# A change to a kernel

A Trainium2 kernel in Tile for eight cores. Each change is traced through the code before it is run; then its result is given, and at the end why.

## The inputs

From the reference program:

~~~python
D_MODEL = 1024
BATCH = 1
SEQ = 1024
DEPTH = 2
CHUNK = 64
EPS = 1e-6
D_CONV = D_MODEL // 2
N_CONV_GROUPS = 4
CONV_WIDTH = 31
D_POOL = D_MODEL // 2
POOL_WINDOWS = (2, 4, 8, 16)
N_POOL_GROUPS = len(POOL_WINDOWS)
POOL_GROUP = D_POOL // N_POOL_GROUPS
HG_HEADS = 8
HG_DK = D_MODEL // HG_HEADS
HG_DV = HG_DK
D_HG = HG_HEADS * HG_DK
D_FF = -(-8 * D_MODEL // (3 * 256)) * 256
N_EVEN = (DEPTH + 1) // 2
N_ODD = DEPTH // 2
kernel_name = "hybrid_conformer_pool_hgrn2_trunk"
_drawn_inputs = setup_float32
def setup_float32(seed: int = 0) -> dict:
    key = jax.random.key(0)
    ks = jax.random.split(key, 20)
    nrm = lambda k, shape, s: jax.random.normal(k, shape, jnp.float32) * s
    gain = lambda k, shape: 1.0 + 0.05 * jax.random.normal(k, shape, jnp.float32)
    d_in0 = 2 * D_CONV + D_POOL
    return {
        "x": jax.random.normal(ks[0], (BATCH, SEQ, D_MODEL), jnp.float32),
        "norm_mix_g": gain(ks[1], (DEPTH, D_MODEL)),
        "norm_ffn_g": gain(ks[2], (DEPTH, D_MODEL)),
        "final_g": gain(ks[3], (D_MODEL,)),
        "cp_w_in": nrm(ks[4], (N_EVEN, D_MODEL, d_in0), D_MODEL ** -0.5),
        "cp_dw_w": nrm(ks[5], (N_EVEN, CONV_WIDTH, D_CONV), CONV_WIDTH ** -0.5),
        "cp_dw_b": nrm(ks[6], (N_EVEN, D_CONV), 0.01),
        "cp_ln_g": gain(ks[7], (N_EVEN, D_CONV)),
        "cp_ln_b": nrm(ks[8], (N_EVEN, D_CONV), 0.01),
        "cp_pool_w": nrm(ks[9], (N_EVEN, N_POOL_GROUPS, POOL_GROUP, POOL_GROUP), POOL_GROUP ** -0.5),
        "cp_pool_scale": gain(ks[10], (N_EVEN, D_POOL)),
        "cp_w_out": nrm(ks[11], (N_EVEN, D_CONV + D_POOL, D_MODEL), (D_CONV + D_POOL) ** -0.5),
        "hg_w_in": nrm(ks[12], (N_ODD, D_MODEL, 4 * D_HG), D_MODEL ** -0.5),
        "hg_lb_logits": nrm(ks[13], (DEPTH, D_HG), 0.1),
        "hg_gn_g": gain(ks[14], (N_ODD, D_HG)),
        "hg_w_out": nrm(ks[15], (N_ODD, D_HG, D_MODEL), D_HG ** -0.5),
        "ffn_w1": nrm(ks[16], (DEPTH, D_MODEL, D_FF), D_MODEL ** -0.5),
        "ffn_w3": nrm(ks[17], (DEPTH, D_MODEL, D_FF), D_MODEL ** -0.5),
        "ffn_w2": nrm(ks[18], (DEPTH, D_FF, D_MODEL), D_FF ** -0.5),
    }
def setup_float32(seed=0):
    import zlib
    import numpy as np
    out = dict(_drawn_inputs(seed))
    spreads = {}
    factors = {'cp_dw_b': 4.37, 'cp_ln_b': 8.0, 'hg_gn_g': 2.713}
    for name, (base, spread) in spreads.items():
        noise = np.random.default_rng([zlib.crc32(name.encode()), seed]).standard_normal(out[name].shape)
        drawn = base * np.exp(spread * noise) if base else spread * noise
        out[name] = __import__('jax').numpy.asarray(drawn.astype(out[name].dtype))
    for name, factor in factors.items():
        out[name] = (out[name] * factor).astype(out[name].dtype)
    return out
def setup_inputs():
    return {k: jnp.asarray(v).astype(jnp.bfloat16) for k, v in setup_float32(0).items()}
~~~

## The kernel

This version passes the check below. Parts that the changes do not touch are left out, as marked.

~~~python
import numpy as np
import ml_dtypes
import concourse.bass as bass
from concourse import mybir
from concourse.libnrt import PhysicalAddress, get_dma_mask_from_physical
from concourse.replica_groups import logical_to_physical_core_id
BF = mybir.dt.bfloat16
F32 = mybir.dt.float32
U8 = mybir.dt.uint8
ALU = mybir.AluOpType
ACTF = mybir.ActivationFunctionType
ET = mybir.EngineType
G8 = [list(range(8))]
T = 256
HALO = 32
TH = T + HALO
EPS = 1e-6
NLEV = 7
def input_shard_spec():
    return {
        "hg_w_out": (None, "hbm", None),
        "ffn_w1": (None, None, "hbm"),
        "ffn_w3": (None, None, "hbm"),
        "ffn_w2": (None, "hbm", None),
        "cp_dw_w": (None, None, "hbm"),
        "cp_dw_b": (None, "hbm"),
        "cp_ln_g": (None, "hbm"),
        "cp_ln_b": (None, "hbm"),
        "cp_pool_w": (None, "hbm", None, None),
        "cp_pool_scale": (None, "hbm"),
        "hg_lb_logits": (None, "hbm"),
        "hg_gn_g": (None, "hbm"),
    }
def _tables():
    ident = np.eye(128, dtype=np.float32).astype(ml_dtypes.bfloat16)
    lm = np.zeros((128, NLEV, 64), np.uint8)
    for l in range(NLEV):
# ... lines 38 to 41 left out
    tab = np.zeros((8, 8 + 4 * 17), np.float32)
    for pid in range(8):
        s, h = pid // 2, pid % 2
        tab[pid, 0] = 1.0 if s > 0 else 0.0
        for j in range(3):
            tab[pid, 1 + j] = 1.0 if j < s else 0.0
            tab[pid, 4 + j] = 0.0 if j < s else 1.0
        inv = tab[pid, 8:].reshape(2, 2, 17)
        t = np.arange(16) + T * s
        wins = ((2, 4), (8, 16))
        for a in range(2):
            for b in range(2):
                w = wins[a][b]
                inv[a, b, 0] = 1.0 / w if a == h else 0.0
                inv[a, b, 1:] = w / np.minimum(t + 1, w)
    return ident, lm, tab
def bc(ap, shape):
    return ap.to_broadcast(list(shape))
def kernel(tc, ins, outs):
    nc = tc.nc
    out = outs[0]
    identN, lmN, flagsN = _tables()
    identD = nc.inline_tensor(identN, name="identc")
    lmD = nc.inline_tensor(lmN, name="lmaskc")
    flagsD = nc.inline_tensor(flagsN, name="flagsc")
    psp = nc.sync.partition_id()
    s_sp = nc.sync.snap(psp // 2)
    h_sp = nc.sync.snap(psp % 2)
    def mm(o, l, r, start, stop):
        nc.tensor.matmul(o, l, r, start=start, stop=stop, skip_group_check=True)
    with (
        tc.sbuf_pool(name="pers", bufs=1) as P,
        tc.psum_pool(name="ps", bufs=8) as PS,
    ):
        def psum(dt=F32, shape=(128, 512)):
            return PS.tile(list(shape), dt, name="ps", tag="ps")
        ident = P.tile([128, 128], BF, name="ident")
        halfid = P.tile([128, 128], BF, name="halfid")
        ones = P.tile([128, 128], BF, name="ones")
        pmask = P.tile([128, 2, 64], BF, name="pmask")
        lmask = P.tile([128, NLEV, 64], U8, name="lmask")
        flags = P.tile([128, 76], F32, name="flags")
        vec = P.tile([128, 114], F32, name="vec")
        h = [P.tile([128, T], F32, name=f"h{i}") for i in range(8)]
        hb = [P.tile([128, T], BF, name=f"hb{i}") for i in range(8)]
        sq = [P.tile([128, T], BF, name=f"sq{i}") for i in range(8)]
        rstd = P.tile([128, T], F32, name="rstd")
        partT = P.tile([128, 8, T], BF, name="partT")
        recv = [P.tile([128, 8, T], BF, name=f"recv{j}") for j in range(3)]
        gT = [P.tile([128, T], BF, name=f"gT{i}") for i in range(11)]
        stS = P.tile([128, 4], F32, name="stS")
        stR = P.tile([128, 4], F32, name="stR")
        lst = P.tile([128, 520], BF, name="lst")
        lrv = P.tile([128, 3, 520], BF, name="lrv")
        def ffn_weights(l):
            d = {}
            for nm, src in (("w1", ins["ffn_w1"]), ("w3", ins["ffn_w3"])):
                v = src[l].rearrange("(k p) f -> p k f", p=128)
                d[nm + "a"] = P.tile([128, 8, 640], BF, name=f"{nm}a_{l}", tag=nm + "a")
                d[nm + "b"] = P.tile([128, 8, 768], BF, name=f"{nm}b_{l}", tag=nm + "b")
                d[nm + "v"] = v
            return d
        def ffn_down_weights(d, l):
            v = ins["ffn_w2"][l].rearrange("(k p) f -> p k f", p=128)
            d["w2a"] = P.tile([128, 11, 512], BF, name=f"w2a_{l}", tag="w2a")
            d["w2b"] = P.tile([128, 11, 512], BF, name=f"w2b_{l}", tag="w2b")
            d["w2v"] = v
        def gate_dma(dst, src, anchor):
            i = nc.sync.dma_start(out=dst, in_=src)
            if anchor is not None:
                tc.add_manual_dep(i.ins, anchor.ins.name, mybir.DependencyInfo(mybir.DependencyClass.Sync, mybir.DependencyReason.DATA), reason="pace")
        def load_up(d, part_, anchor, names=("w1", "w3")):
            for nm in names:
                lo, hi = (0, 640) if part_ == "a" else (640, 1408)
                gate_dma(d[nm + part_][:], d[nm + "v"][:, :, lo:hi], anchor)
        def load_down(d, anchor):
            gate_dma(d["w2a"][:], d["w2v"][:, :, 0:512], anchor)
            gate_dma(d["w2b"][:], d["w2v"][:, :, 512:1024], anchor)
        tick = P.tile([128, 4], BF, name="tick")
        tock = P.tile([128, 8, 4], BF, name="tock")
        if True:
            semi = [0]
            def nsem():
                semi[0] += 1
                return cc.sems[semi[0] - 1]
            def send_sib(dst, src, lsem):
                sem = nsem()
                for arm in tc.SwitchCoreId([ET.Pool], n=128):
                    me = arm.pa.phys
                    to = me ^ 1
                    pa = PhysicalAddress.from_phys(to)
                    mask = get_dma_mask_from_physical(me, to)
                    cc.remote_dma(dst, src, remote_sem=sem, pid=pa.pnc, routing_id=pa.rid, dma_engine_mask=mask, local_sem=lsem)
                cc.wait_inc(sem, 16, acquire=[dst])
            def sent(lsem, n, src):
                cc.wait_inc(lsem, 16 * n, acquire_for_writing=[src], block_collective=True)
            def send_state():
                sem, ls = nsem(), nsem()
                for arm in tc.SwitchCoreId([ET.Pool], n=512):
                    me = int(arm) % 128
                    rank = arm.logical % 8
                    phys = [logical_to_physical_core_id(arm.logical - rank + r, arm.node_id_4) for r in range(8)]
                    for r in range(rank + 2, 8, 2):
                        pa = PhysicalAddress.from_phys(phys[r], node_id=arm.node_id_4)
                        mask = get_dma_mask_from_physical(me, phys[r])
                        cc.remote_dma(lrv[:, rank // 2, :], lst[:], remote_sem=sem, pid=pa.pnc, routing_id=pa.rid, dma_engine_mask=mask, local_sem=ls)
                    got = sum(get_dma_mask_from_physical(phys[r], me).bit_count() for r in range(rank % 2, rank, 2))
                    if got:
                        cc.wait_inc(sem, got, acquire=[lrv[:]])
                return ls
            def state_sent(ls):
                for arm in tc.SwitchCoreId([ET.Pool], n=512):
                    me = int(arm) % 128
                    rank = arm.logical % 8
                    phys = [logical_to_physical_core_id(arm.logical - rank + r, arm.node_id_4) for r in range(8)]
                    n = sum(get_dma_mask_from_physical(me, phys[r]).bit_count() for r in range(rank + 2, 8, 2))
                    if n:
                        cc.wait_inc(ls, n, acquire_for_writing=[lst[:]], block_collective=True)
            M0cm = tc.sbuf_pool(name="m0", bufs=1)
            M0 = M0cm.__enter__()
            xin = ins["x"][0]
            xm = [M0.tile([128, 1024], BF, name=f"xm{t}") for t in range(2)]
            xh = M0.tile([HALO, 1024], BF, name="xh")
            cwi = [[M0.tile([128, 4, 256], BF, name=f"cwi{j}{a}") for a in range(2)] for j in range(3)]
            wv = ins["cp_w_in"][0].rearrange("(a k p) (j g f) -> j a g p k f", p=128, j=3, g=2, k=4)
            vr1 = M0.tile([94, 128], BF, name="vr1")
            vr2 = M0.tile([20, 128], BF, name="vr2")
            start = tc.manual_schedule(engines={ET.PE, ET.DVE, ET.Activation})
            start.__enter__()
            dumm = P.tile([128, 1], F32, name="dumm")
            warm = M0.tile([128, 512], BF, name="warm")
            mhalf = P.tile([128, 1], F32, name="mhalf")
            nc.vector.memset(dumm[:], 0.0)
            nc.vector.memset(warm[:], 0.0)
            nc.vector.memset(mhalf[:], -0.5)
            epsk = P.tile([128, 1], F32, name="epsk")
            eps1 = P.tile([128, 1], F32, name="eps1")
            nc.vector.memset(epsk[:], 1024.0 * EPS)
            nc.vector.memset(eps1[:], EPS)
            nc.vector.memset(ones[:], 1.0)
            nc.scalar.dma_start(out=ident[:], in_=identD[:, :])
            nc.scalar.activation(dumm[:], dumm[:], ACTF.Sqrt)
            xv = xin.rearrange("(s t p) d -> s p t d", t=2, p=128)
            nc.sync.dma_start(out=xm[0][:], in_=xv[bass.ds(s_sp, 1), :, 0].squeeze(0))
            pact = nc.scalar.partition_id()
            s_act = nc.scalar.snap(pact // 2)
            nc.scalar.dma_start(out=xm[1][:], in_=xv[bass.ds(s_act, 1), :, 1].squeeze(0))
            nc.scalar.dma_start(out=flags[:], in_=flagsD[bass.ds(pact, 1), :].to_broadcast([128, 76]))
            hblk = nc.sync.snap((s_sp * 8 + 31) % 32)
            nc.sync.dma_start(out=xh[:], in_=xin.rearrange("(b p) d -> b p d", p=HALO)[bass.ds(hblk, 1)].squeeze(0))
            for b in range(2):
                nc.gpsimd.dma_start(out=vr1[32 + 31 * b:63 + 31 * b, :], in_=ins["cp_dw_w"][0][:, 128 * b:128 * b + 128])
            nc.gpsimd.dma_start(out=vr1[0:16, :], in_=ins["norm_mix_g"].rearrange("l (k p) -> (l k) p", p=128))
            nc.gpsimd.dma_start(out=vr1[16:32, :], in_=ins["norm_ffn_g"].rearrange("l (k p) -> (l k) p", p=128))
            for j in (1, 0, 2):
                for a in range(2):
                    nc.sync.dma_start(out=cwi[j][a][:], in_=wv[j, a, bass.ds(h_sp, 1)].squeeze(0))
            pdve = nc.vector.partition_id()
            h_dve = nc.vector.snap(pdve % 2)
            for r, nm in ((0, "cp_dw_b"), (2, "cp_ln_g"), (4, "cp_ln_b"), (6, "cp_pool_scale")):
                nc.gpsimd.dma_start(out=vr2[r:r + 2, :], in_=ins[nm].rearrange("o (c q) -> (o c) q", q=128))
            nc.gpsimd.dma_start(out=vr2[8:16, :], in_=ins["hg_lb_logits"].rearrange("l (c q) -> (l c) q", q=128))
            nc.gpsimd.dma_start(out=vr2[16:20, :], in_=ins["hg_gn_g"].rearrange("o (c q) -> (o c) q", q=128))
            pw = M0.tile([128, 2, 128], BF, name="pw")
            nc.gpsimd.dma_start(out=pw[:], in_=ins["cp_pool_w"][0].rearrange("g c d -> c g d"))
            nc.gpsimd.dma_start(out=lmask[:], in_=lmD[:, :, :])
            cwo = M0.tile([128, 4, 1024], BF, name="cwo")
            for half in (1, 0):
                nc.sync.dma_start(out=cwo[:, 2 * half:2 * half + 2, :], in_=ins["cp_w_out"][0].rearrange("(a g k p) d -> a g p k d", a=2, g=2, p=128)[half, bass.ds(h_sp, 1)].squeeze(0))
            W0 = ffn_weights(0)
            ffn_down_weights(W0, 0)
            load_up(W0, "a", None)
            ident32 = P.tile([128, 128], F32, name="ident32")
            wps = psum()
            for _ in range(10):
                mm(wps[:], warm[:, 0:128], warm[:], True, True)
            def rpow(dst, src, scale, eps):
                n = dst.shape[1]
                nc.vector.tensor_scalar(out=dst, in0=src, scalar1=scale, scalar2=eps, op0=ALU.mult, op1=ALU.add)
                nc.gpsimd.tensor_tensor(out=dst, in0=dst, in1=bc(mhalf[0:dst.shape[0], :], (dst.shape[0], n)), op=ALU.pow)
            def spread(o, col):
                n = col.shape[0]
                mm(o, bc(col, (n, 128)), ident32[0:n, 0:n], True, True)
            xn = [M0.tile([128, 1024], BF, name=f"xn{t}") for t in range(3)]
            xss = [M0.tile([128, 1], F32, name=f"xss{t}") for t in range(3)]
            hb0 = M0.tile([128, 8, TH], BF, name="hb0")
# ... lines 228 to 230 left out
            diag = [M0.tile([128, 31, 128], BF, name=f"diag{b}") for b in range(2)]
            wdw = M0.tile([128, 62], BF, name="wdw")
            dleft = [[(0, j) for j in range(31)] + [(1, j) for j in range(31)]]
            dleft = dleft[0]
            def diag_act(n):
                for _ in range(min(n, len(dleft))):
                    b, j = dleft.pop(0)
                    nc.scalar.activation(diag[b][:, j, :], ident[:], ACTF.Copy, scale=vec[:, 32 + 31 * b + j:33 + 31 * b + j])
            def diag_dve(n):
                n = min([n, len(dleft)] + [sum(1 for q in dleft if q[0] == dleft[0][0])] if dleft else [0])
                if n:
                    b, j = dleft[0]
                    del dleft[:n]
                    c = 31 * b + j
                    nc.vector.tensor_tensor(out=diag[b][:, j:j + n, :], in0=bc(ident[:].unsqueeze(1), (128, n, 128)), in1=bc(wdw[:, c:c + n].unsqueeze(2), (128, n, 128)), op=ALU.mult)
            xs2 = M0.tile([128, 6], F32, name="xs2")
            dgx = [M0.tile([128, 128], BF, name=f"dgx{t}") for t in range(3)]
            def stat_sq(t):
                nc.scalar.activation(xn[t][:, 0:512], xsrc[t][:, 0:512], ACTF.Square, accum_out=xs2[:, 2 * t:2 * t + 1])
                nc.vector.scalar_tensor_tensor(out=xn[t][:, 512:1024], in0=xsrc[t][:, 512:1024], scalar=1.0, in1=xsrc[t][:, 512:1024], op0=ALU.mult, op1=ALU.mult, accum_out=xs2[:, 2 * t + 1:2 * t + 2])
            def stat_add(t):
                nc.vector.tensor_scalar(out=xs2[:, 2 * t + 1:2 * t + 2], in0=xs2[:, 2 * t + 1:2 * t + 2], scalar1=1.0 / 1024, scalar2=EPS, op0=ALU.mult, op1=ALU.add)
                nc.scalar.activation(xss[t][:], xs2[:, 2 * t:2 * t + 1], ACTF.Sqrt, scale=1.0 / 1024, bias=xs2[:, 2 * t + 1:2 * t + 2])
            def stat_halo():
                nc.scalar.activation(xn[2][0:HALO, :], xh[:], ACTF.Square, accum_out=xs2[0:HALO, 4:5])
                nc.scalar.activation(xss[2][0:HALO, :], xs2[0:HALO, 4:5], ACTF.Sqrt, scale=1.0 / 1024, bias=eps1[0:HALO, :])
            def stat_diag(t):
                n = xnum[t]
                nc.vector.reciprocal(xss[t][0:n, :], xss[t][0:n, :])
                if t == 2:
                    nc.vector.tensor_scalar(out=dgx[t][0:n, 0:n], in0=ident[0:n, 0:n], scalar1=xss[t][0:n, :], scalar2=flags[0:n, 0:1], op0=ALU.mult, op1=ALU.mult)
                else:
                    nc.vector.tensor_scalar(out=dgx[t][:], in0=ident[:], scalar1=xss[t][:], scalar2=None, op0=ALU.mult)
            def xtrans(t):
                n = xnum[t]
                r = []
                for a in range(1 if t == 2 else 2):
                    pt = psum()
                    for k in range(8 if t == 2 else 4):
                        kk_ = 4 * a + k
                        mm(pt[:, k * n:(k + 1) * n], xsrc[t][0:n, kk_ * 128:(kk_ + 1) * 128], dgx[t][0:n, 0:n], True, True)
                    r.append(pt)
                return r
            def xscale(t, pts):
                n = xnum[t]
                w = xoff[t]
                for a, pt in enumerate(pts):
                    m = 8 // len(pts)
                    if a == 1 and t == 1:
                        for k in range(m):
                            nc.scalar.activation(hb0[:, m + k, w:w + n], pt[:, k * n:(k + 1) * n], ACTF.Copy, scale=vec[:, m + k:m + k + 1])
                    else:
                        nc.vector.tensor_tensor(out=hb0[:, m * a:m * a + m, w:w + n], in0=pt[:, 0:m * n].rearrange("p (k t) -> p k t", t=n), in1=bc(vec[:, m * a:m * a + m].unsqueeze(2), (128, m, n)), op=ALU.mult)
            vps = psum(BF, (128, 1024))
            nc.tensor.transpose(vps[:, 0:94], vr1[:], ident[0:94, 0:94])
            for _ in range(2):
                mm(wps[:], warm[:, 0:128], warm[:], True, True)
            stat_sq(0)
            stat_add(0)
            stat_sq(1)
            stat_diag(0)
            xp0 = xtrans(0)
            stat_add(1)
            nc.vector.tensor_copy(vec[:, 0:94], vps[:, 0:94])
            stat_halo()
            stat_diag(1)
            xp1 = xtrans(1)
            nc.gpsimd.memset(lrv[:], 0.0)
            nc.gpsimd.memset(tick[:], 0.0)
            shared = [r[:] for r in recv] + [stR[:], lrv[:], tock[:]]
            cc1 = tc.collective(replica_groups=G8, shared_outs=shared, sems=28)
            cc = cc1.__enter__()
            xscale(0, xp0)
            zps = {}
            def zmm(js, lo, hi):
                for j in js:
                    if j not in zps:
                        zps[j] = psum()
                    for k in range(8):
                        mm(zps[j][:, lo:hi], cwi[j // 2][k // 4][:, k % 4, (j % 2) * 128:(j % 2) * 128 + 128], hb0[:, k, lo:hi], k == 0, k == 7)
            zmm((2, 3), HALO, HALO + 128)
            xscale(1, xp1)
            stat_diag(2)
            xp2 = xtrans(2)
            xscale(2, xp2)
            zmm((2, 3), HALO + 128, TH)
            zmm((2, 3), 0, HALO)
            wdwc = nc.vector.tensor_copy(wdw[:], vps[:, 32:94])
            load_up(W0, "b", wdwc, ("w1",))
            nc.vector.tensor_scalar(out=vec[:, 8:32], in0=vec[:, 8:32], scalar1=32.0, scalar2=None, op0=ALU.mult)
            nc.scalar.activation(dumm[:], dumm[:], ACTF.Tanh)
            idp = ident[:].rearrange("p (b two) -> p b two", two=2)
            nc.vector.tensor_copy(pmask[:, 0], idp[:, :, 0])
            nc.vector.tensor_tensor(out=pmask[:, 1], in0=idp[:, :, 0], in1=idp[:, :, 1], op=ALU.add)
            rtok = P.tile([128, 2], F32, name="rtok")
            qeps = P.tile([128, 4], F32, name="qeps")
            rden = P.tile([128, 2], F32, name="rden")
            def rms_k(st, k, fast=False):
                for t in range(2):
                    mm(st[:, t:t + 1], sq[k][:, 128 * t:128 * t + 128], ones[:, 0:1], k == 0 and t == 0, k == 7)
                if k == 7 and fast:
                    nc.scalar.activation(rden[:], st[:, 0:2], ACTF.Sqrt, bias=epsk[:])
                    nc.scalar.activation(dumm[:], dumm[:], ACTF.Silu)
                    nc.vector.reciprocal(rtok[:], rden[:])
                    for a in range(2):
                        nc.gpsimd.tensor_tensor(out=qeps[:, 2 * a:2 * a + 2], in0=rden[:], in1=rden[:], op=ALU.mult)
                    nc.gpsimd.tensor_scalar(out=qeps[:], in0=qeps[:], scalar1=128.0 * EPS, scalar2=None, op0=ALU.mult)
                elif k == 7:
                    rpow(rtok[:], st[:, 0:2], 1.0, 1024.0 * EPS)
            def rms_spread(fast=False):
                sb = psum()
                for t in range(2):
                    spread(sb[:, 128 * t:128 * t + 128], rtok[:, t:t + 1])
                (nc.vector.tensor_copy if fast else nc.scalar.copy)(rstd[:], sb[:, 0:T])
            zmm((0, 1, 4, 5), 0, TH)
            av = M0.tile([128, 2, TH], BF, name="av")
            gg = M0.tile([128, 2, TH], F32, name="gg")
            uu = M0.tile([128, 2, TH], F32, name="uu")
# ... lines 349 to 369 left out
            lb = P.tile([128, 4], F32, name="lb")
            oml = P.tile([128, 4], F32, name="oml")
            fa = P.tile([128, 4], F32, name="fa")
# ... lines 373 to 377 left out
            noml = P.tile([128, 4], F32, name="noml")
            nc.vector.tensor_scalar(out=noml[:], in0=oml[:], scalar1=-1.0, scalar2=None, op0=ALU.mult)
            kb0 = P.tile([128, 4], F32, name="kb0")
            nc.vector.tensor_scalar(out=kb0[:], in0=fa[:], scalar1=-1.0, scalar2=1.0, op0=ALU.mult, op1=ALU.add)
            cps = [psum(), psum()]
            ac = M0.tile([128, 2, T], BF, name="ac")
            ac2 = M0.tile([128, 2, T], BF, name="ac2")
            def conv(b):
                for j in range(31):
                    mm(cps[b][:, 0:T], diag[b][:, j, :], av[:, b, 2 + j:2 + j + T], j == 0, j == 30)
                nc.scalar.activation(ac[:, b], cps[b][:, 0:T], ACTF.Identity, scale=0.5, bias=vec[:, 94 + b:95 + b])
                nc.scalar.activation(ac2[:, b], cps[b][:, 0:T], ACTF.Square, scale=0.5, bias=vec[:, 94 + b:95 + b])
            conv(0)
            acc = M0.tile([128, 2, T], F32, name="pa0")
            ww = [uu]
            for i, sh in enumerate((1, 2, 4, 8)):
                dst = M0.tile([128, 2, TH], F32, name=f"win{i}")
# ... lines 395 to 398 left out
            dd = M0.tile([128, 2, T], BF, name="dd")
            inv4 = flags[:, 8:76].rearrange("p (a b n) -> p a b n", a=2, b=2)
            for b in range(2):
                w0, w1 = ww[1 + b], ww[3 + b]
                for a, w_ in enumerate((w0, w1)):
                    nc.vector.tensor_tensor(out=w_[:, b, HALO:HALO + 16], in0=w_[:, b, HALO:HALO + 16], in1=inv4[:, a, b, 1:17], op=ALU.mult)
                nc.vector.scalar_tensor_tensor(out=acc[:, b], in0=w0[:, b, HALO:TH], scalar=inv4[:, 0, b, 0:1], in1=uu[:, b, HALO:TH], op0=ALU.mult, op1=ALU.subtract)
                nc.vector.scalar_tensor_tensor(out=dd[:, b], in0=w1[:, b, HALO:TH], scalar=inv4[:, 1, b, 0:1], in1=acc[:, b], op0=ALU.mult, op1=ALU.add)
            conv(1)
            pps = psum()
            pT = M0.tile([128, 2, T], BF, name="pT")
            for b in range(2):
                mm(pps[:, b * T:(b + 1) * T], pw[:, b], dd[:, b], True, True)
            sps = psum()
            for t in range(2):
                for q_, src in enumerate((ac, ac2)):
                    for b in range(2):
                        c = 2 * q_ + t
                        mm(sps[:, c:c + 1], src[:, b, 128 * t:128 * t + 128], ones[:, 0:1], b == 0, b == 1)
            nc.vector.tensor_copy(stS[:], sps[:, 0:4])
            lsem = nsem()
            send_sib(stR[:], stS[:], lsem)
            sent(lsem, 1, stS[:])
            for b in range(2):
                nc.scalar.activation(pT[:, b], pps[:, b * T:(b + 1) * T], ACTF.Copy, scale=vec[:, 100 + b:101 + b])
            cops = [psum() for _ in range(5)]
            KMAP = {0: (0, 0), 1: (1, 0), 2: (2, 0), 3: (2, 1), 4: (3, 0), 5: (3, 1), 6: (4, 0), 7: (4, 1)}
            def pool_out(i):
                for n_, kb in enumerate((2, 3)):
                    for k in sorted(KMAP):
                        if KMAP[k][0] == i:
                            a = KMAP[k][1]
                            mm(cops[i][:, a * T:(a + 1) * T], cwo[:, kb, k * 128:(k + 1) * 128], pT[:, kb % 2], n_ == 0 and a == 0, False)
            mu = M0.tile([128, 2], F32, name="mu")
            rs = M0.tile([128, 2], F32, name="rs")
            aT = M0.tile([128, 2, T], BF, name="aT")
            tt = M0.tile([128, 2, T], F32, name="tt")
            lnadd = nc.vector.tensor_tensor(out=stS[:], in0=stS[:], in1=stR[:], op=ALU.add)
            load_up(W0, "b", lnadd, ("w3",))
            nc.vector.tensor_scalar(out=mu[:], in0=stS[:, 0:2], scalar1=1.0 / 512, scalar2=None, op0=ALU.mult)
# ... lines 439 to 465 left out
            def after(i, anchor, why):
                tc.add_manual_dep(i.ins, anchor.ins.name, mybir.DependencyInfo(mybir.DependencyClass.Sync, mybir.DependencyReason.DATA), reason=why)
# ... lines 468 to 472 left out
                def view(k):
                    ps, o = banks[k]
                    return ps[:, o:o + T]
                def first(pc):
                    mms(pc, banks)
                    k0, k1 = pc[0], pc[-1] + 1
                    ps, o = banks[k0]
                    nc.scalar.copy(partT[:, k0:k1, :], ps[:, o:o + (k1 - k0) * T].rearrange("p (a t) -> p a t", a=k1 - k0))
                    send_sib(rv[:, k0:k1, :], partT[:, k0:k1, :], lsem)
                    nsent[0] += 1
                    if nsent[0] == len(pieces):
                        sent(lsem, len(pieces), partT[:])
                def resid(pc):
                    for k in pc:
                        nc.vector.tensor_tensor(out=h[k][:], in0=view(k), in1=res(k), op=ALU.add)
                def second(pc):
                    for k in pc:
                        last_add[0] = nc.vector.tensor_tensor(out=h[k][:], in0=h[k][:] if res else view(k), in1=rv[:, k, :], op=ALU.add)
                        sc = vec[:, gcol + k:gcol + k + 1]
                        if k % 2 == 0 or k == 1:
                            nc.vector.tensor_scalar(out=hb[k][:], in0=h[k][:], scalar1=sc, scalar2=None, op0=ALU.mult)
                        else:
                            nc.scalar.activation(hb[k][:], h[k][:], ACTF.Copy, scale=sc)
                        nc.scalar.square(sq[k][:], h[k][:])
                def addx(pc):
                    for k in pc:
                        for t in range(2):
                            mm(view(k)[:, 128 * t:128 * t + 128], xm[t][:, k * 128:(k + 1) * 128], ident[:], False, False)
# ... lines 501 to 507 left out
            def order(text):
                return [(c[0], int(c[1])) for c in text.split()]
# ... lines 510 to 514 left out
            def cp_out(pc, banks):
                for k in pc:
                    banks[k] = (cops[KMAP[k][0]], KMAP[k][1] * T)
                for kb in (0, 1):
                    for k in pc:
                        i, a = KMAP[k]
                        mm(cops[i][:, a * T:(a + 1) * T], cwo[:, kb, k * 128:(k + 1) * 128], aT[:, kb], False, kb == 1)
# ... lines 522 to 525 left out
            H = Hcm.__enter__()
            hwv = ins["hg_w_in"][0].rearrange("(k p) (j g f) -> j g p k f", p=128, j=4, g=2)
            hw = {}
            for nm, j in (("f", 1), ("q", 0)):
                hw[nm] = H.tile([128, 8, 512], BF, name="hw" + nm, tag={"f": "hwfg", "q": "hwq"}[nm])
                gate_dma(hw[nm][:], hwv[j, bass.ds(h_sp, 1)].squeeze(0), last_add[0])
            tmpb = [P.tile([128, T], F32, name=f"tmpb{i}") for i in range(3)]
            tmp3 = [P.tile([128, T], BF, name=f"tmp3_{i}") for i in range(3)]
            slb = [P.tile([128, T], BF, name=f"slb{i}") for i in range(3)]
            def hk(k):
                return hb[k][:]
            def ffn_up(W, NA):
                def col(nm, f, k):
                    if f < 5:
                        return W[nm + "a"][:, k, f * 128:(f + 1) * 128]
                    return W[nm + "b"][:, k, (f - 5) * 128:(f - 4) * 128]
                def act(f, ps):
                    t1, sl, t3 = tmpb[f % 3], slb[f % 3], tmp3[f % 3]
                    nc.vector.tensor_tensor(out=t1[:], in0=ps[:, 0:T], in1=rstd[:], op=ALU.mult)
                    last_silu[0] = silus[f] = nc.scalar.activation(sl[:], t1[:], ACTF.Silu)
                    nc.vector.tensor_tensor(out=t3[:], in0=ps[:, T:2 * T], in1=rstd[:], op=ALU.mult)
                    nc.vector.tensor_tensor(out=gT[f][:], in0=t3[:], in1=sl[:], op=ALU.mult)
# ... lines 548 to 574 left out
            inc = cc.remote_dma_broadcast_einops(tock[:], tick[:], remote_sem=tsem, repeat="R p f -> S p R f")
            cc.wait_inc(tsem, inc, acquire=[tock[:]])
            def ffn0_down(pc, banks):
                ps = psum()
                for a, k in enumerate(pc):
                    banks[k] = (ps, a * T)
                    w2 = W0["w2a"] if k < 4 else W0["w2b"]
                    c = (k % 4) * 128
                    for f in range(11):
                        mm(ps[:, a * T:(a + 1) * T], w2[:, f, c:c + 128], gT[f][:], f == 0, f == 10)
            finish(ffn0_down, P5, O5, 8, 1, lambda k: h[k][:])
            hw["i"] = H.tile([128, 8, 512], BF, name="hwi", tag="hwio")
            gate_dma(hw["i"][:], hwv[2, bass.ds(h_sp, 1)].squeeze(0), last_add[0])
            hw["g"] = H.tile([128, 8, 512], BF, name="hwg", tag="hwfg")
            gate_dma(hw["g"][:], hwv[3, bass.ds(h_sp, 1)].squeeze(0), last_add[0])
            ffn_down_weights(W1, 1)
            fF = H.tile([128, 4, T], F32, name="fF")
            kk0 = H.tile([128, 4, T], BF, name="kk0")
            th = H.tile([128, 4, T], F32, name="th", tag="th")
            tg = H.tile([128, 4, T], F32, name="tg", tag="th")
            V = H.tile([128, 2, 512], BF, name="V")
            qb = H.tile([128, 4, T], BF, name="qb")
            ql = [H.tile([128, 2, T], BF, name=f"ql{p}") for p in range(2)]
            gate = H.tile([128, 4, T], BF, name="gate")
            sct = H.tile([128, 2, 4, 128], BF, name="sct")
            sc2 = H.tile([128, 4, 128], BF, name="sc2")
            def keep(n):
                ps = psum()
                for _ in range(n):
                    mm(ps[:, 0:128], ident[:], ident[:], True, True)
            def proj(nm, p, between=None):
                ps = psum()
                for k in range(8):
                    if k == 5 and between is not None:
                        between()
                    for a in range(2):
                        hd = 2 * p + a
                        mm(ps[:, a * T:(a + 1) * T], hw[nm][:, k, hd * 128:(hd + 1) * 128], hk(k), k == 0 and a == 0, k == 7)
                return ps
            def v2(ps):
                return ps[:].rearrange("p (a t) -> p a t", a=2)
            hgm = tc.manual_schedule(engines={ET.DVE, ET.Activation, ET.Pool})
            hgm.__enter__()
            es = H.tile([128, 4, 16], F32, name="es")
# ... lines 619 to 644 left out
            def tlevel():
                v = Tm[-1].rearrange("p (b two) -> p b two", two=2)
                n = v.shape[1]
                tn = H.tile([128, n], F32, name=f"tm{len(Tm)}")
                nc.vector.tensor_tensor(out=tn[:], in0=v[:, :, 0], in1=v[:, :, 1], op=ALU.mult)
                Tm.append(tn[:])
            def eslevel(l):
                m = 1 << (l - 4)
                ev = es[:].rearrange("p h (b two m) -> p (h b) two m", two=2, m=m)[:, :, 0, :]
                tv = Tm[l].rearrange("p (b two) -> p b two", two=2)[:, :, 1]
                nc.vector.tensor_tensor(out=ev, in0=ev, in1=bc(tv.unsqueeze(2), (128, 64 // (2 * m), m)), op=ALU.mult)
            def halves(ap, l):
                return ap.rearrange("p h t -> p (h t)").rearrange("p (b two m) -> p b two m", two=2, m=1 << l)
            def mult(l, right):
                m = 1 << l
                tv = Tm[l].rearrange("p (b two) -> p b two", two=2)
                return bc(tv[:, :, 0 if right else 1].unsqueeze(2), (128, 4 * T // (2 * m), m))
            K8 = H.tile([128, 4, T], BF, name="k8")
            Kl = [kk0]
            def klevel(l):
                kn = H.tile([128, 4, T], BF, name=f"kl{l}")
                sv, dv = halves(Kl[-1][:], l), halves(kn[:], l)
                if l == 0:
                    hb_ = 4 * T // 4
                    for z in range(2):
                        nc.gpsimd.tensor_tensor(out=dv[:, z * hb_:(z + 1) * hb_, 0, :], in0=sv[:, z * hb_:(z + 1) * hb_, 0, :], in1=mult(l, False)[:, z * hb_:(z + 1) * hb_, :], op=ALU.mult)
                else:
                    nc.gpsimd.tensor_tensor(out=dv[:, :, 0, :], in0=sv[:, :, 0, :], in1=mult(l, False), op=ALU.mult)
                nc.scalar.copy(dv[:, :, 1, :], sv[:, :, 1, :])
                Kl.append(kn)
            def kfull():
                for t in range(2):
                    w = slice(128 * t, 128 * t + 128)
                    nc.gpsimd.tensor_tensor(out=K8[:, :, w].rearrange("p h (b m) -> p h b m", m=16), in0=Kl[4][:, :, w].rearrange("p h (b m) -> p h b m", m=16), in1=bc(es[:, :, 8 * t:8 * t + 8].unsqueeze(3), (128, 4, 8, 16)), op=ALU.mult)
            qpar = qb[:].rearrange("p h (b two) -> p h b two", two=2)
            spar = sct[:].rearrange("p a h (b two) -> p (a h) b two", two=2)
            def score_pair(odd):
                ps = psum()
                src = Kl[1] if odd else kk0
                for t in range(2):
                    for hd in range(4):
                        i = 4 * t + hd
                        mm(ps[:, i * 64:(i + 1) * 64], src[:, hd, 128 * t:128 * t + 128], qpar[:, hd, 64 * t:64 * t + 64, odd], True, True)
                nc.vector.tensor_tensor(out=spar[:, :, :, odd], in0=ps[:].rearrange("p (a b) -> p a b", a=8), in1=bc(pmask[:, odd].unsqueeze(1), (128, 8, 64)), op=ALU.mult)
# ... lines 689 to 741 left out
            def fill(n):
                for _ in range(n):
                    next(filler, None)
            def qstart(p):
                nc.vector.tensor_tensor(out=ql[p][:], in0=qb[:, 2 * p:2 * p + 2], in1=fF[:, 2 * p:2 * p + 2], op=ALU.mult)
# ... lines 747 to 777 left out
            kt = H.tile([128, 2, 4, 128], BF, name="kt")
# ... lines 779 to 791 left out
            hwo = H.tile([128, 4, 1024], BF, name="hwo", tag="hwio")
# ... lines 793 to 814 left out
            Dj = H.tile([128, 3, 4], F32, name="Dj")
            S0 = H.tile([128, 512], BF, name="S0")
            S1 = H.tile([128, 512], BF, name="S1")
# ... lines 818 to 824 left out
            oT = [H.tile([128, 2, T], BF, name=f"oT{i}") for i in range(2)]
            og = [H.tile([128, 2, T], BF, name=f"og{i}") for i in range(2)]
            osq = [H.tile([128, 2, T], BF, name=f"osq{i}") for i in range(2)]
            otk = [H.tile([128, 4], F32, name=f"otk{i}") for i in range(2)]
            def corr(src, p, last):
                for a in range(2):
                    hd = 2 * p + a
                    mm(ob[p][:, a * T:(a + 1) * T], src[:, hd * 128:(hd + 1) * 128], ql[p][:, a], False, last)
# ... lines 833 to 838 left out
            otb = [H.tile([128, 4], BF, name=f"otb{i}") for i in range(2)]
# ... lines 840 to 851 left out
            for p in range(2):
                sb = psum()
                for c in range(4):
                    mm(sb[:, 128 * c:128 * c + 128], bc(otb[p][:, c:c + 1], (128, 128)), ident[:], True, True)
                nc.vector.tensor_tensor(out=oT[p][:], in0=og[p][:], in1=v2(sb), op=ALU.mult)
            hgm.__exit__(None, None, None)
            ops_ = [psum() for _ in range(5)]
            def hg_mm(kb, d):
                i, a = KMAP[d]
                mm(ops_[i][:, a * T:(a + 1) * T], hwo[:, kb, d * 128:(d + 1) * 128], oT[kb // 2][:, kb % 2], kb == 0 and a == 0, kb == 3)
# ... lines 862 to 864 left out
            def hg_out(pc, banks):
                for k in pc:
                    banks[k] = (ops_[KMAP[k][0]], KMAP[k][1] * T)
                for kb in (2, 3):
                    for d in pc:
                        hg_mm(kb, d)
            finish(hg_out, PS5, OS5, 24, 2, lambda k: h[k][:], True)
            load_down(W1, last_add[0])
            Hcm.__exit__(None, None, None)
            Zcm = tc.sbuf_pool(name="z", bufs=1, reuse_waits="tile")
            Z = Zcm.__enter__()
            frecv = Z.tile([128, 2, 1024], BF, name="frecv")
            parts = [(0, 0, 512), (1, 512, 128), (1, 0, 256), (1, 768, 128)]
            gat = [Z.tile([128, 8, w], BF, name=f"gat{i}") for i, (_, _, w) in enumerate(parts)]
            state_sent(state_sem)
            nc.gpsimd.tensor_copy(tick[:], tock[:, 0, :])
            cc1.__exit__(None, None, None)
            cc2 = tc.collective(replica_groups=G8, shared_outs=[frecv[:]] + [g[:] for g in gat], sems=12)
            cc = cc2.__enter__()
            semi[0] = 0
            ffn_up(W1, 4)
            frow = Z.tile([128, 1024], BF, name="frow")
            nc.sync.dma_start(out=frow[:], in_=ins["final_g"][:].unsqueeze(0).to_broadcast([128, 1024]))
            hres = [Z.tile([128, T], BF, name=f"hres{i}") for i in range(8)]
            for i in range(8):
                after(nc.scalar.copy(hres[i][:], h[i][:]), silus[4], "late")
            y = Z.tile([128, 2, 1024], F32, name="y")
            fpart = Z.tile([128, 2, 1024], BF, name="fpart")
            ysq = Z.tile([128, 512], BF, name="ysq")
            ysd = Z.tile([128, 512], BF, name="ysd")
            ss = Z.tile([128, 8], F32, name="ss")
            yr = Z.tile([128, 2], F32, name="yr")
            yd = Z.tile([128, 2], F32, name="yd")
            yeps = Z.tile([128, 1], F32, name="yeps")
            epsq = Z.tile([128, 1], F32, name="epsq")
            nc.vector.memset(epsq[:], EPS * EPS)
            after(nc.vector.tensor_copy(yd[:, 0:1], frow[:, bass.ds(h_dve, 1)]), silus[4], "late")
            lsem, ls = nsem(), nsem()
            def send_root(us):
                sems = [nsem() for _ in us]
                for arm in tc.SwitchCoreId([ET.Pool], n=512):
                    me = int(arm) % 128
                    rank = arm.logical % 8
                    phys = [logical_to_physical_core_id(arm.logical - rank + r, arm.node_id_4) for r in range(8)]
                    if rank == 0:
                        n = sum(get_dma_mask_from_physical(p, me).bit_count() for p in phys[1:])
                        for u, sem in zip(us, sems):
                            cc.wait_inc(sem, n, acquire=[gat[u][:, 1:8, :]])
                    else:
                        pa = PhysicalAddress.from_phys(phys[0], node_id=arm.node_id_4)
# ... lines 915 to 917 left out
                        if us[-1] == len(parts) - 1:
                            cc.wait_inc(ls, len(parts) * mask.bit_count(), acquire_for_writing=[g[:, 0, :] for g in gat], block_collective=True)
            def put(u, anchor):
                t, c0, w = parts[u]
                ov = out.rearrange("o (s t p) c -> t p (o s) c", s=4, t=2)[t][:, :, c0:c0 + 2 * w]
                gv = gat[u][:].rearrange("p (s g) c -> p s (g c)", g=2)
                q = nc.sync.dma_start(out=ov, in_=gv)
                if anchor is not None:
                    after(q, anchor, "pace")
# ... lines 927 to 941 left out
            def up_add(u, dve=False):
                t, c0, w = units[u]
                q = nc.vector.tensor_tensor(out=y[:, t, c0:c0 + w], in0=ups[u][:, 0:w], in1=frecv[:, t, c0:c0 + w], op=ALU.add)
                v = y[:, t, c0:c0 + w]
                if dve:
                    nc.vector.scalar_tensor_tensor(out=ysd[:, 0:w], in0=v, scalar=1.0, in1=v, op0=ALU.mult, op1=ALU.mult, accum_out=ss[:, u:u + 1])
                else:
                    nc.scalar.activation(ysq[:, 0:w], v, ACTF.Square, accum_out=ss[:, u:u + 1])
                return q
            yf = Z.tile([128, 256], F32, name="yf")
            def mine(v, c0, w):
                return v[:, c0:c0 + 2 * w].rearrange("p (a c) -> p a c", a=2)[:, bass.ds(h_dve, 1), :].squeeze(1)
            def up_part(t, us):
                nc.vector.tensor_scalar(out=yr[:, t:t + 1], in0=ss[:, us[0]:us[0] + 1], scalar1=1.0 / 1024, scalar2=yeps[:], op0=ALU.mult, op1=ALU.add)
                for u in us[1:]:
                    nc.vector.scalar_tensor_tensor(out=yr[:, t:t + 1], in0=ss[:, u:u + 1], scalar=1.0 / 1024, in1=yr[:, t:t + 1], op0=ALU.mult, op1=ALU.add)
            def up_norm(t, u):
                nc.scalar.activation(yd[:, t:t + 1], ss[:, u:u + 1], ACTF.Sqrt, scale=1.0 / 1024, bias=yr[:, t:t + 1])
                nc.vector.reciprocal(yd[:, t:t + 1], yd[:, t:t + 1])
            def up_out(t):
                us = [u for u in range(len(parts)) if parts[u][0] == t]
                for u in us:
                    _, c0, w = parts[u]
                    if u == 2:
                        nc.scalar.activation(gat[u][:, 0, :], yf[:], ACTF.Copy, scale=yd[:, t:t + 1])
                    else:
                        nc.vector.scalar_tensor_tensor(out=gat[u][:, 0, :], in0=mine(y[:, t], c0, w), scalar=yd[:, t:t + 1], in1=mine(frow, c0, w), op0=ALU.mult, op1=ALU.mult)
                send_root(us)
# ... lines 970 to 999 left out
~~~

## The check

Each version is built for the chip and then run in the instruction-level simulator with its race detector on. The run must end, and the outputs must be finite and agree with the reference within bounds. A version can fail by a data race, a semaphore race, a deadlock, NaN or inf, wrong values, a read of memory that it has not written, or a refusal by the build. The simulator fills memory that was never written with NaN and refuses most reads of bytes that still belong to an earlier tile. Tile gives a tile its slot at its first write; tiles of one tag take their slots in the order in which the code first writes them, while other ready work may be reordered; a deadlock over slots is found when the kernel is built. The race detector takes semaphore waits and drains, with what follows from them, as order. Queue order serves between TensorE's matmuls and transposes, except in the row-tile case below; on another engine it does not order a compute instruction's write after an earlier compute instruction's read, whatever the distance. It also counts as data races, when nothing orders them, two engines on one PSUM bank and 32-partition quadrant, reads included; two matmuls from different row tiles of one tiling mode into one bank and quadrant; and two Pool instructions in which different Q7 cores both read or both write the same 16 partitions, the cores being counted from each operand's start partition. A wait on an engine's compute instruction covers its earlier compute instructions. Most reads of SBUF or PSUM bytes last written under another tensor's name are refused, padding included.

## Change 1, to the kernel above

~~~diff
--- before.py
+++ after.py
@@ -18,6 +18,7 @@
 NLEV = 7
 def input_shard_spec():
     return {
+        "x": (None, ("core_a", "core_b"), None),
         "hg_w_out": (None, "hbm", None),
         "ffn_w1": (None, None, "hbm"),
         "ffn_w3": (None, None, "hbm"),
@@ -64,9 +65,6 @@
     identD = nc.inline_tensor(identN, name="identc")
     lmD = nc.inline_tensor(lmN, name="lmaskc")
     flagsD = nc.inline_tensor(flagsN, name="flagsc")
-    psp = nc.sync.partition_id()
-    s_sp = nc.sync.snap(psp // 2)
-    h_sp = nc.sync.snap(psp % 2)
     def mm(o, l, r, start, stop):
         nc.tensor.matmul(o, l, r, start=start, stop=stop, skip_group_check=True)
     with (
@@ -135,6 +133,26 @@
                 cc.wait_inc(sem, 16, acquire=[dst])
             def sent(lsem, n, src):
                 cc.wait_inc(lsem, 16 * n, acquire_for_writing=[src], block_collective=True)
+            def send_halo():
+                sem, ls = nsem(), nsem()
+                for arm in tc.SwitchCoreId([ET.Pool], n=512):
+                    me = int(arm) % 128
+                    rank = arm.logical % 8
+                    phys = [logical_to_physical_core_id(arm.logical - rank + r, arm.node_id_4) for r in range(8)]
+                    if rank < 6:
+                        pa = PhysicalAddress.from_phys(phys[rank + 2], node_id=arm.node_id_4)
+                        mask = get_dma_mask_from_physical(me, phys[rank + 2])
+                        cc.remote_dma(xh[:], xm[1][128 - HALO:128, :], remote_sem=sem, pid=pa.pnc, routing_id=pa.rid, dma_engine_mask=mask, local_sem=ls)
+                    if rank >= 2:
+                        cc.wait_inc(sem, get_dma_mask_from_physical(phys[rank - 2], me).bit_count(), acquire=[xh[:]])
+                return ls
+            def halo_sent(ls):
+                for arm in tc.SwitchCoreId([ET.Pool], n=512):
+                    me = int(arm) % 128
+                    rank = arm.logical % 8
+                    phys = [logical_to_physical_core_id(arm.logical - rank + r, arm.node_id_4) for r in range(8)]
+                    if rank < 6:
+                        cc.wait_inc(ls, get_dma_mask_from_physical(me, phys[rank + 2]).bit_count(), acquire_for_writing=[xm[1][:]], block_collective=True)
             def send_state():
                 sem, ls = nsem(), nsem()
                 for arm in tc.SwitchCoreId([ET.Pool], n=512):
@@ -173,29 +191,35 @@
             mhalf = P.tile([128, 1], F32, name="mhalf")
             nc.vector.memset(dumm[:], 0.0)
             nc.vector.memset(warm[:], 0.0)
+            nc.vector.memset(xh[:], 0.0)
+            nc.vector.memset(lrv[:], 0.0)
+            nc.vector.memset(tick[:], 0.0)
             nc.vector.memset(mhalf[:], -0.5)
             epsk = P.tile([128, 1], F32, name="epsk")
             eps1 = P.tile([128, 1], F32, name="eps1")
             nc.vector.memset(epsk[:], 1024.0 * EPS)
             nc.vector.memset(eps1[:], EPS)
             nc.vector.memset(ones[:], 1.0)
+            xv = xin.rearrange("(t p) d -> p t d", t=2, p=128)
+            nc.sync.dma_start(out=xm[0][:], in_=xv[:, 0])
+            psp = nc.sync.partition_id()
+            h_sp = nc.sync.snap(psp % 2)
+            nc.scalar.dma_start(out=xm[1][:], in_=xv[:, 1])
             nc.scalar.dma_start(out=ident[:], in_=identD[:, :])
             nc.scalar.activation(dumm[:], dumm[:], ACTF.Sqrt)
-            xv = xin.rearrange("(s t p) d -> s p t d", t=2, p=128)
-            nc.sync.dma_start(out=xm[0][:], in_=xv[bass.ds(s_sp, 1), :, 0].squeeze(0))
-            pact = nc.scalar.partition_id()
-            s_act = nc.scalar.snap(pact // 2)
-            nc.scalar.dma_start(out=xm[1][:], in_=xv[bass.ds(s_act, 1), :, 1].squeeze(0))
-            nc.scalar.dma_start(out=flags[:], in_=flagsD[bass.ds(pact, 1), :].to_broadcast([128, 76]))
-            hblk = nc.sync.snap((s_sp * 8 + 31) % 32)
-            nc.sync.dma_start(out=xh[:], in_=xin.rearrange("(b p) d -> b p d", p=HALO)[bass.ds(hblk, 1)].squeeze(0))
+            shared = [r[:] for r in recv] + [stR[:], lrv[:], tock[:], xh[0:HALO, :]]
+            cc1 = tc.collective(replica_groups=G8, shared_outs=shared, sems=30)
+            cc = cc1.__enter__()
             for b in range(2):
                 nc.gpsimd.dma_start(out=vr1[32 + 31 * b:63 + 31 * b, :], in_=ins["cp_dw_w"][0][:, 128 * b:128 * b + 128])
-            nc.gpsimd.dma_start(out=vr1[0:16, :], in_=ins["norm_mix_g"].rearrange("l (k p) -> (l k) p", p=128))
-            nc.gpsimd.dma_start(out=vr1[16:32, :], in_=ins["norm_ffn_g"].rearrange("l (k p) -> (l k) p", p=128))
+            nc.scalar.dma_start(out=vr1[0:16, :], in_=ins["norm_mix_g"].rearrange("l (k p) -> (l k) p", p=128))
+            nc.scalar.dma_start(out=vr1[16:32, :], in_=ins["norm_ffn_g"].rearrange("l (k p) -> (l k) p", p=128))
+            halo_sem = send_halo()
             for j in (1, 0, 2):
                 for a in range(2):
                     nc.sync.dma_start(out=cwi[j][a][:], in_=wv[j, a, bass.ds(h_sp, 1)].squeeze(0))
+                    if (j, a) == (1, 1):
+                        nc.sync.dma_start(out=flags[:], in_=flagsD[bass.ds(psp, 1), :].to_broadcast([128, 76]))
             pdve = nc.vector.partition_id()
             h_dve = nc.vector.snap(pdve % 2)
             for r, nm in ((0, "cp_dw_b"), (2, "cp_ln_g"), (4, "cp_ln_b"), (6, "cp_pool_scale")):
@@ -258,7 +282,7 @@
                 n = xnum[t]
                 nc.vector.reciprocal(xss[t][0:n, :], xss[t][0:n, :])
                 if t == 2:
-                    nc.vector.tensor_scalar(out=dgx[t][0:n, 0:n], in0=ident[0:n, 0:n], scalar1=xss[t][0:n, :], scalar2=flags[0:n, 0:1], op0=ALU.mult, op1=ALU.mult)
+                    nc.vector.tensor_scalar(out=dgx[t][0:n, 0:n], in0=ident[0:n, 0:n], scalar1=xss[t][0:n, :], scalar2=None, op0=ALU.mult)
                 else:
                     nc.vector.tensor_scalar(out=dgx[t][:], in0=ident[:], scalar1=xss[t][:], scalar2=None, op0=ALU.mult)
             def xtrans(t):
@@ -295,11 +319,6 @@
             stat_halo()
             stat_diag(1)
             xp1 = xtrans(1)
-            nc.gpsimd.memset(lrv[:], 0.0)
-            nc.gpsimd.memset(tick[:], 0.0)
-            shared = [r[:] for r in recv] + [stR[:], lrv[:], tock[:]]
-            cc1 = tc.collective(replica_groups=G8, shared_outs=shared, sems=28)
-            cc = cc1.__enter__()
             xscale(0, xp0)
             zps = {}
             def zmm(js, lo, hi):
@@ -419,6 +438,7 @@
             lsem = nsem()
             send_sib(stR[:], stS[:], lsem)
             sent(lsem, 1, stS[:])
+            halo_sent(halo_sem)
             for b in range(2):
                 nc.scalar.activation(pT[:, b], pps[:, b * T:(b + 1) * T], ACTF.Copy, scale=vec[:, 100 + b:101 + b])
             cops = [psum() for _ in range(5)]
~~~

### Trace

1. The diff, in order.
   - Spec: `x` gets `(None, ("core_a", "core_b"), None)`.
   - `psp`, `s_sp` and `h_sp` leave the top; `psp` and `h_sp` return after the `xm[0]` load.
   - `send_halo` and `halo_sent` are new: two semaphores, source `xm[1][96:128, :]`, destination `xh`.
   - DVE memsets are added for `xh`, `lrv` and `tick`; the Pool memsets of the last two go.
   - The `xm` loads become static. The HBM load of `xh`, `pact`, `s_act` and `hblk` go.
   - `cc1` opens earlier, with `xh[0:HALO, :]` shared and 30 semaphores instead of 28.
   - Two `vr1` loads go to the ACT queue, and the `flags` load to SP between `cwi` loads.
   - `stat_diag(2)` loses its flag factor.
   - `halo_sent(halo_sem)` follows `sent(lsem, 1, stS[:])`.

2. Shapes. Is the shard the same 256 rows as before? The two axes with no "hbm" should give four pieces of SEQ = 1024, so `ins["x"][0]` is [256, 1024]. `"(t p) d -> p t d"` with t=2, p=128 fits exactly, and `xv[:, 0]`, `xv[:, 1]` are [128, 1024], the shapes of `xm[0]` and `xm[1]`. The old code took block s = pid // 2. "hbm" is pid % 2: `h_sp` selects the half of `cp_w_in` that matches the "hbm" part of `cp_dw_w`. The two other axes, in the order named, then give s = 2a + b if core_a is the major axis. The axis definition is not printed; nothing visible contradicts it. This remains a residual risk.

3. Halo contents. The old block was (8s + 31) % 32 in units of 32 rows. For s=1 it is 39 % 32 = 7, rows 224..255; for s=2 it is 15, rows 480..511; for s=3 it is 23, rows 736..767. The new sender for rank 2 is rank 0, whose `xm[1]` holds rows 128..255. Partitions 96..127 are rows 224..255, equal to the old block. Rank 7 gets from rank 5 (s=2) its local rows 224..255, globally 736..767, equal again. Partition 96+i goes to partition i, and a DMA may move between partitions. Row order is kept.

4. Ranks 0 and 1: does dropping the flag give NaN or a wrong halo? They receive nothing, so `xh` holds the zeros of `nc.vector.memset(xh[:], 0.0)`. `stat_halo` gives sum 0 and `Sqrt` with bias `eps1` = 1e-6, so about 1e-3; the reciprocal is about 1000. `dgx[2]` is 1000 on its diagonal, and 0 * 1000 = 0 in the matmul. The old version multiplied by flag 0, also giving 0. For s > 0 the flag was 1. The values agree, and nothing is infinite.

5. Who orders the local memset of `xh` against the neighbour's remote write? The memset on DVE is written before `cc1 = tc.collective(... shared_outs=shared ...)`, and `shared` now contains `xh[0:HALO, :]`, the whole tile since `HALO` is its partition count. A collective has ready signals that its peers wait for, and Tile tracks the write to a shared output before the signal. `lrv` travels the same path: memset, then share, then remote write. Its memset now runs on DVE while the signal comes from elsewhere, so the dependence crosses engines, which Tile covers with a semaphore. The list line with `xh` closes this possible race.

6. Semaphore counts. `send_halo` takes `sem, ls = nsem(), nsem()`, indices 0 and 1 on every core. 28 + 2 = 30 keeps the later `nsem` calls within range. On rank 2 `sem` is raised only by rank 0's transfer, and the wait is `get_dma_mask_from_physical(phys[rank - 2], me).bit_count()`, with the arguments of the sender's mask: sender first, receiver second. A middle rank, 4: it sends to 6 with mask(4,6) and waits for mask(2,4). Last, rank 7: it sends nothing and waits for mask(5,7). Ranks 0 and 1 send and do not wait. `halo_sent` waits `ls` for mask(me, rank+2) on ranks 0..5 only. `send_state` and `state_sent` count per mask bit likewise. One writer per semaphore and one wait leave no other increment to meet it.

7. Can the transfer read `xm[1]` before it is loaded? `nc.scalar.dma_start(out=xm[1][:], in_=xv[:, 1])` is traced earlier, so the remote DMA's read depends on that write, and Tile emits the wait. Concurrent reads by `stat_sq(1)` and `xtrans(1)` are reads against reads.

8. Can `xm[1]` be overwritten during the send? `M0` is released later and the H pool takes the bytes. `halo_sent` acquires `xm[1][:]` for writing, with `block_collective=True`, before that release. The order holds on ranks 0..5; ranks 6 and 7 have no send.

9. Deadlock. In the manual ACT order `stat_halo()` precedes the remaining ACT work, and it now waits for a peer. The peer's Pool needs its own `xm[1]` load and the ready signals of its peers, its target among them. Readiness needs the DVE memsets, which stand at the head of DVE's order with no wait on any core. Each arm issues its send before its wait: rank 2 sends to 4 without needing the data from 0. The chain has no cycle. Pool work after it, the `vr2`, `pw` and `lmask` loads, is delayed, but `stat_sq`, `stat_add`, `stat_diag(0)`, `xtrans(0)` and `stat_halo` need none of it. They need `ident` (ACT queue), `xm`, `xh` and `eps1`. `vr1` rows 32..93 are Pool DMAs placed before the send. Is there a loop where Pool waits for ACT and ACT for Pool? Pool's halo needs `xm[1]`, whose DMA is issued by ACT ahead of any activation. There is none.

10. Visibility of the received halo. The wait carries `acquire=[xh[:]]`, and `stat_halo` and `xtrans(2)` are traced after it; on ranks 0 and 1 the memset under the same name is the writer. Bytes of `xh` outside partitions 0..31 are not touched: `xnum` for t=2 is evidently 32, as `stat_halo` uses `0:HALO` (the definition is in the lines left out).

11. Moved loads. `flags` has SP as its queue and `psp` as its index; `psp` comes from `nc.sync.partition_id()`, the same engine, as `pact` was for ACT. The first printed read of `flags` is now `inv4`, a tracked dependence. The parts of `vr1` are disjoint rows 0..15, 16..31 and 32..93, all before the transpose. `s_sp`, `s_act`, `pact` and `hblk` have no remaining printed use. `h_sp` is defined before the `cwi` loads that read it.

12. Legality. The DVE memsets are into SBUF bf16 and have no inputs. `tick` is read by the broadcast later, with a tracked dependence across engines. `scalar2=None` with only `op0` is the form already on the `else` branch. No tile is added, so space is unchanged.

13. Weighing. No certain fault emerged. The riskiest new access is the remote write into `xh` against its local memset, closed by `xh[0:HALO, :]` in `shared` after the memset. What is left is the unseen axis naming and how a remote DMA splits 32 partitions over its engine mask, on which the Trainium skill does not say anything for this call. The forecast is a pass.

Verdict before the run: it passes the check (chance of passing: 77 in 100).

### Result

The version passed the check.

## Why change 1 passed

A near version deadlocked:

~~~text
concourse.bass_interp.DeadlockException: Deadlock detected!
Core 0, ins I-2227, BassTilePoolBoundary (release boundary of pool m0) from kernel.py::542 deadlocked waiting for instruction I-6057, InstRemoteWaitInc from kernel.py::155 to complete in instruction I-2227
Core 0, ins I-2227, BassTilePoolBoundary (release boundary of pool m0) from kernel.py::542 deadlocked waiting for instruction I-6334, InstRemoteWaitInc from kernel.py::155 to complete in instruction I-2227
Core 0, ins I-2227, BassTilePoolBoundary (release bo
~~~

From that version to this one:

~~~diff
--- before.py
+++ after.py
@@ -439,4 +439,5 @@
             send_sib(stR[:], stS[:], lsem)
             sent(lsem, 1, stS[:])
+            halo_sent(halo_sem)
             for b in range(2):
                 nc.scalar.activation(pT[:, b], pps[:, b * T:(b + 1) * T], ACTF.Copy, scale=vec[:, 100 + b:101 + b])
@@ -897,5 +898,4 @@
             gat = [Z.tile([128, 8, w], BF, name=f"gat{i}") for i, (_, _, w) in enumerate(parts)]
             state_sent(state_sem)
-            halo_sent(halo_sem)
             nc.gpsimd.tensor_copy(tick[:], tock[:, 0, :])
             cc1.__exit__(None, None, None)
~~~

The weakest place is the end of `xm[1]`'s life. `halo_sent` announces a count with `acquire_for_writing=[xm[1][:]]`, so its waits count as accesses to a tile of pool `m0`. This version calls `halo_sent(halo_sem)` right after `sent(lsem, 1, stS[:])`. The near version called it after `state_sent(state_sem)`, beside the `gat` tiles of pool `z`.

Its message shows `BassTilePoolBoundary (release boundary of pool m0)`, I-2227, waiting for `InstRemoteWaitInc` I-6057 and I-6334. Both come from the same source line, likely two arms of `halo_sent`. The boundary has to wait for accesses that the program places much later, and those stand behind work that needs the released space. The exact path back is not in the message. The rule comes from the message and the code: an access to a pool's tile must be written before that pool closes if it would otherwise stand behind work that needs the released space. The close of `M0cm` is not printed; the boundary's lower id agrees with it lying before the late call. That no other line differs pins the cause to the call's place.

The deadlock names Tile's boundary, so it likely arises before any program exists, and nothing would reach a chip. The chip outcome of this version is not run.

The trace in hindsight. Step 8 decided it: it put the `halo_sent` wait "before that release". It saw an overwrite there, however, and not the deadlock that the near version shows; step 9's search for a cycle left the pool boundary out, and step 13 named the memset of `xh` instead.

Step 9 is too wide in "Pool work after it, the `vr2`, `pw` and `lmask` loads, is delayed": the `cc.wait_inc` in `send_halo` lacks `block_collective=True`, so it executes nothing itself and holds no engine. The send itself, which needs `xm[1]` loaded, could delay those loads.

Step 6 leaves out the join, so its "no other increment to meet it" is false. `stat_halo` stands after the arms, so on every rank it waits for the largest count that any arm announces, and the join pads the smaller counts, those of ranks 0 and 1 included, up to it.

Step 8's release and its "H pool takes the bytes" rest on left-out lines, step 10's `xnum` too. Steps 2 (axis order) and 5 (ready signal after the memset) were partly guesses; the pass settles both for the simulator.

To carry over. When a remote send reads a tile of a scoped pool, check that its `acquire_for_writing` wait is written before that pool closes; a later wait makes the release boundary wait on an instruction behind it.
